# A change to a kernel

A Trainium2 kernel in raw Bass. Each change is traced through the code before it is run; then its result is given, and at the end why.

## The inputs

From the reference program:

~~~python
D_MODEL = 1024
BATCH = 1
SEQ = 256
DEPTH = 1
ATTN_HEADS = 8
HEAD_DIM = 64
ATTN_W = ATTN_HEADS * HEAD_DIM
MOBA_BLOCK = 256
MOBA_TOPK = 3
Q_CHUNK = 64
POOL_GROUPS = 4
POOL_GROUP_W = 128
POOL_W = POOL_GROUPS * POOL_GROUP_W
POOL_WINDOWS = (2, 4, 8, 16)
NUM_BUCKETS = 32
MAX_DISTANCE = 128
D_FF = 2816
CONV_W = 3
EPS = 1e-6
IN_W = 3 * ATTN_W + POOL_W + 2 * D_MODEL
DEPTH_2 = 2
N_MIXERS = 2
A_Q_HEADS = D_MODEL // HEAD_DIM
A_KV_HEADS = A_Q_HEADS // 4
A_GROUP = A_Q_HEADS // A_KV_HEADS
WINDOW = 128
B_HEADS = D_MODEL // HEAD_DIM
BLOCK = 128
REL_BUCKETS = 32
REL_MAX_DIST = 128
FORGET_BIAS_INIT = 2.0
N_A_LAYERS = (DEPTH_2 + 1) // 2
N_B_LAYERS = DEPTH_2 // 2
A_IN = (A_Q_HEADS + 2 * A_KV_HEADS) * HEAD_DIM
B_IN = 3 * B_HEADS * HEAD_DIM + B_HEADS
_drawn_inputs = setup_inputs
def setup_inputs(seed=0):
    out = dict(first_inputs(seed))
    for name, value in second_inputs(seed + 1).items():
        if name != "x":
            out[name + "_2"] = value
    return out
def setup_inputs(seed=0):
    import zlib
    import numpy as np
    out = dict(_drawn_inputs(seed))
    spreads = {}
    factors = {'ada_b': 3.575,
     'norm1_g': 8.0,
     'q_norm_g': 8.0,
     'k_norm_g': 8.0,
     'rel_bias': 8.0,
     'pool_scale': 8.0,
     'w_branch_attn': 6.409,
     'norm2_g': 8.0,
     'conv_b': 8.0,
     'norm_g_2': 7.436,
     'swa_q_g_2': 8.0,
     'swa_k_g_2': 8.0,
     'swa_sink_2': 64.0,
     'fox_b_f_2': 28.769,
     'fox_q_g_2': 8.0,
     'fox_k_g_2': 8.0}
    for name, (base, spread) in spreads.items():
        noise = np.random.default_rng([zlib.crc32(name.encode()), seed]).standard_normal(out[name].shape)
        drawn = base * np.exp(spread * noise) if base else spread * noise
        out[name] = __import__('jax').numpy.asarray(drawn.astype(out[name].dtype))
    for name, factor in factors.items():
        out[name] = (out[name] * factor).astype(out[name].dtype)
    return out
~~~

## The kernel

This version passes the check below. Parts that the changes do not touch are left out, as marked.

~~~python
from contextlib import ExitStack
import numpy as np
import concourse.bass as bass
from concourse import mybir
F32 = mybir.dt.float32
F32R = mybir.dt.float32r
ALU = mybir.AluOpType
ACT = mybir.ActivationFunctionType
P = 128
D = 1024
T = 256
KD = D // P
FF = 2816
HD = 64
UNIT = 2048
CW = 256
NS = 5
FIT = FF // CW
EPS = 1e-6
NEG = -1e30
LOWEST = -3e38
KINDS = ["moba", "conv", "ffn", "swa", "ffn", "ffn", "fox", "ffn"]
NST = len(KINDS)
# ... lines 24 to 26 left out
PLAIN_NO = [sum(k == "ffn" for k in KINDS[:s]) for s in range(NST)]
HEADS = {"moba": 8, "swa": 16, "fox": 16}
HEAD0 = [sum(HEADS.get(k, 0) for k in KINDS[:s]) for s in range(NST)]
OUT_UNITS = {"moba": 20, "swa": 6, "fox": 12}
BLOCKS = {"moba": [1, 0, 2], "swa": [2, 0, 1], "fox": [2, 0, 4, 3, 1, 5]}
NORMED = {"moba": [(0, 0), (0, 1), (1, 0), (1, 1)],
# ... lines 33 to 39 left out
ROWS_FROM = {"swa": 8, "fox": 16}
ROWS_STEP = {"swa": (3, 3, 2), "fox": (7, 7, 6, 6, 8, 6, 0, 4, 4)}
PARTS = [(0, 0), (1, 0), (0, 1), (1, 1), (2, 0), (2, 1)]
PRO_CHUNKS = 4
PIECES = 4
CHUNKS_IN = [6, 6, 12, 0, 9, 9, 0, 2]
ATTENTIONS = [s for s, k in enumerate(KINDS) if k in HEADS]
# ... lines 47 to 80 left out
C_ADAB2, C_CONVB, C_PSCALE, C_GAIN = (128, 256), 200, 244, 248
# ... lines 82 to 91 left out
def build(nc, a, consts, buckets, out):
    ctx = ExitStack()
    with ctx:
        def sb(name, shape, dt=F32):
            return ctx.enter_context(nc.sbuf_tensor(name, shape, dt))
        def sem(name):
            return ctx.enter_context(nc.semaphore(name))
        hi = sb("hi", [P, NS, UNIT], F32R)
# ... lines 100 to 126 stand in the diff
        mask = sb("mask", [P, 2 * P])
        inverses = sb("inverses", [P, 64])
        ones = sb("ones", [P, P])
        f_w = sb("f_w", [P, KD, 16])
        f_hi = sb("f_hi", [P, 2 * KD, 16], F32R)
        f_lo = sb("f_lo", [P, 2 * KD, 16], F32R)
        gate = sb("gate", [P, D])
        c_act = sb("c_act", [P, 16])
        modc = sb("modc", [P, NST, 24])
        acol = sb("acol", [P, NST, 8])
        pro_cols = sb("pro_cols", [P, 2, 2, 4])
        rms = sb("rms", [P, 2, 5])
        eps = sb("eps", [P, 1])
        stat = sb("stat", [P, 3, 8])
        sink = sb("sink", [P, 16])
# ... lines 142 to 144 left out
        rel = sb("rel", [64, 24])
        banks = [ctx.enter_context(nc.psum_tensor(f"bank{b}", [P, 512], F32)) for b in range(8)]
        A, G, M, S = banks[0:4], banks[4:6], banks[6], banks[7]
        P_of = [work[:, 386 * n:386 * n + 386] for n in range(3)]
        PT_of = [work[:, 1158 + 384 * n:1542 + 384 * n] for n in range(2)]
        FIRST, SECOND = slice(0, P), slice(P + 1, P + 1 + T)
        hid_hi = o_hi[:, 0:6, :].rearrange("p (a b) t -> p a b t", a=3)
        hid_lo = o_lo[:, 0:6, :].rearrange("p (a b) t -> p a b t", a=3)
        cv = QT[:, 0:4, :]
        y = QT[:, 4:8, :].rearrange("p (a b) t -> p a (b t)", a=2)
        sil = KT[:, 0:4, :].rearrange("p (a b) t -> p a b t", a=2)
        prod = KT[:, 4:6, :]
        pool_w = KT[:, 4:6, :].rearrange("p a (b c) -> p (a b) c", b=2)
        rows = TB[:, 0:2, :].rearrange("p a (b c) -> p (a b) c", b=2)
        tables = tn[0:33, 0:3, :].rearrange("p a b -> p (a b)")
# ... lines 160 to 166 stand in the diff
            flat(V[:, :, :]), flat(QT[:, :, :]), flat(TB[:, 8:16, :]),
            ada[:, :, :, :].rearrange("p a b c -> p (a b c)")]
        def piece_slot(n):
# ... lines 170 to 173 left out
        def piece_of(n):
            q, _ = piece_slot(n)
            return ada[:, q, :, :] if q < 2 else V[:, q - 2, :].rearrange("p (a b) -> p a b", a=2)
# ... lines 177 to 183 stand in the diff
        rows_full, small_full, x_full = sem("rows_full"), sem("small_full"), sem("x_full")
        c_full, c_turned = sem("c_full"), sem("c_turned")
        rows_clear = sem("rows_clear")
        bias_out, bias_in = sem("bias_out"), sem("bias_in")
# ... lines 188 to 193 left out
        pro_step, pro_turned, pro_added = sem("pro_step"), sem("pro_turned"), sem("pro_added")
        ada_step, ada_used, mod_ready, acol_ready = sem("ada_step"), sem("ada_used"), sem("mod_ready"), sem("acol_ready")
        col_added = sem("col_added")
        gate_turned, gate_ready = sem("gate_turned"), sem("gate_ready")
        acc_done, y_ready, x_ready = sem("acc_done"), sem("y_ready"), sem("x_ready")
# ... lines 199 to 205 left out
        hid_turned = sem("hid_turned")
# ... lines 207 to 209 left out
        p_ready, sig_ready = sem("p_ready"), sem("sig_ready")
        prod_done, bsq_ready, bsum_done = sem("prod_done"), sem("bsq_ready"), sem("bsum_done")
        bstd_ready, brs_ready, bn_ready = sem("bstd_ready"), sem("brs_ready"), sem("bn_ready")
# ... lines 213 to 219 stand in the diff
        ptc_done, pv_done = sem("ptc_done"), sem("pv_done")
        ohi_done, olo_done = sem("ohi_done"), sem("olo_done")
        pool_step, pool_ready, pw_done = sem("pool_step"), sem("pool_ready"), sem("pw_done")
# ... lines 223 to 225 left out
        def wide_bank(u):
            return G[u % 2] if u < 8 else (G[0], G[1], S)[(u - 8) % 3]
        def conv_bank(j, half):
            return G[half] if j else A[2 + half]
        def product_bank(s, b, t):
            if b < 2:
                return A[2 + b] if t else G[b]
            if KINDS[s] == "fox":
                return S if (b, t) == (5, 1) else (G[0], G[1], M)[(2 * (b - 2) + t) % 3]
            return G[t]
        def logit_bank(h):
            return (A if h < SWITCH else G)[h % 2]
        def turn_bank(h):
            return A[2] if h < SWITCH else S
        def value_bank(h):
# ... lines 241 to 258 stand in the diff
        def hid_count(s, j):
            return FIT * FFN_NO[s] + j + 1
        def gu_bank(j, t):
# ... lines 262 to 264 left out
        def ada_columns(c):
            s, part, half = chunk_of(c)
            if s < 2:
                src, first = all_rows(a["ada_w"][0]), 3 * D * s
            else:
                l, stage = divmod(s - 2, 3)
                src, first = all_rows(a["ada_w_2"][l]), 3 * D * stage
            first += D * part + 512 * half
            return src[:, :, first:first + 512]
        def unit_source(s, m):
# ... lines 275 to 289 left out
            first = OUT_UNITS[kind]
# ... lines 291 to 301 left out
        def _(sp):
# ... lines 303 to 312 left out
            def load_up(s, j, part):
                w = order_of(s, j, part)
                up, _ = ffn_weights(s)
                if KINDS[s] == "conv":
                    first = CW * j + FF * part
# ... lines 318 to 320 left out
                for g in range(2):
                    first = FF * g + CW * j
                    sp.dma_start(raw_of(w, 4)[:, :, CW * g:CW * (g + 1)],
                                 all_rows(up)[:, 4 * part:4 * part + 4, first:first + CW]).then_inc(raw_full[w % NS], 16)
# ... lines 325 to 344 left out
            for t in range(2):
                for h in range(2):
                    sp.wait_ge(x_ready, 4 * (NST - 1) + 2 * t + h + 1)
# ... lines 348 to 351 left out
        def _(pool):
# ... lines 353 to 360 left out
            over_partitions = lambda ap: bass.AP(tensor=ap.tensor, offset=ap.offset, ap=[[0, P], [1, 16]])
            pool.dma_start(sink[:, :], over_partitions(a["swa_sink_2"][0:1, :])).then_inc(small_full, 16)
            pool.dma_start(fb[:, :], a["fox_b_f_2"].rearrange("a h -> h a")).then_inc(small_full, 16)
            def by_distance(n, heads):
                src = bass.AP(tensor=scratch.tensor, offset=scratch.offset + n * 16 * 384,
# ... lines 366 to 374 stand in the diff
                    slot, _ = piece_slot(n)
                    if n < 2:
                        pool.wait_ge(pro_step, KD + 1)
# ... lines 378 to 388 stand in the diff
                pool.wait_ge(nsink_done, 1)
                pool.wait_ge(xt_done, 4 * s + 4)
                for h in range(HEADS[KINDS[s]]):
                    n = HEAD0[s] + h
                    if n >= 3:
# ... lines 394 to 410 stand in the diff
                pool.dma_start(scratch[n, 0:heads, :], table_rows[0:heads, n, :]).then_inc(bias_out, 16)
# ... lines 412 to 424 stand in the diff
        def _(act):
            next_hi = 0
            def split_to(w):
                nonlocal next_hi
                while next_hi <= w and next_hi < W0[-1]:
                    n = next_hi
                    act.wait_ge(raw_full[n % NS], 16 * loads_to(n))
                    nc.scalar.activation(hi[:, n % NS, :], raw[:, n % NS, :], ACT.Copy).then_inc(hi_ready, 1)
# ... lines 433 to 437 left out
            def norm_stats(b, t):
                for h in range(2):
                    n = 4 * b + 2 * t + h
                    if b:
                        act.wait_ge(x_ready, 4 * (b - 1) + 2 * t + h + 1)
# ... lines 443 to 447 left out
                    if h == 0:
                        nc.scalar.activation(rms[:, t, 2:3], rms[:, t, 0:1], ACT.Identity, bias=eps[:, 0:1],
                                             scale=1.0 / D).then_inc(half_ready, 1)
                act.wait_ge(half_ready, 2 * b + t + 1)
                nc.scalar.activation(rms[:, t, 3:4], rms[:, t, 1:2], ACT.Sqrt, bias=rms[:, t, 2:3],
                                     scale=1.0 / D).then_inc(std_ready, 1)
            def normed(b, t):
                act.wait_ge(rstd_ready, 2 * b + t + 1)
                for h in range(2):
                    nc.scalar.activation(xn(t, h), x[:, t, 512 * h:512 * (h + 1)], ACT.Copy,
                                         scale=rms[:, t, 4:5]).then_inc(xn_ready, 1)
# ... lines 459 to 490 left out
            def gate_sigmoid(r):
                split_through(0, 10 + r)
                act.wait_ge(unit_done, 9 + r)
                dst = (TB[:, 8 + 2 * r:10 + 2 * r, :] if r < 4 else
# ... lines 495 to 522 left out
            def ffn_step(s, j):
# ... lines 524 to 526 left out
                for t in range(2):
                    if t == 0:
                        act.wait_ge(gu_done, FIT * f + j + 1)
                    else:
                        act.wait_ge(unit_done, last_up + 1)
                    nc.scalar.activation(sil[:, 0, t, :], gu_bank(j, t)[:, 0:CW], ACT.Silu).then_inc(silu_ready, 1)
# ... lines 533 to 535 left out
                act.wait_ge(hid_turned, FIT * f + j + 1)
                nc.scalar.activation(hid_hi[:, j % 3, :, :].rearrange("p a b -> p (a b)"), S[:, :],
                                     ACT.Copy).then_inc(hid_hi_done, 1)
# ... lines 539 to 544 left out
            def block_square(s, e):
                b, t = NORMED[KINDS[s]][e]
                width = HD * normed_heads(s, b)
# ... lines 548 to 550 left out
                nc.scalar.activation(squares[:, e % 2, 0:width], product_bank(s, b, t)[:, 0:width],
                                     ACT.Square).then_inc(bsq_ready, 1)
            def block_root(s, e):
                act.wait_ge(bsum_done, N0[s] + e + 1)
                n = normed_heads(s, NORMED[KINDS[s]][e][0])
                nc.scalar.activation(hstd[:, e % 2, 0:n], hstd[:, e % 2, 0:n], ACT.Sqrt, bias=eps[:, 0:1],
                                     scale=1.0 / HD).then_inc(bstd_ready, 1)
            def block_roots(s, e):
                act.wait_ge(bsum_done, N0[s] + e + 2)
                nc.scalar.activation(hstd[:, :, :], hstd[:, :, :], ACT.Sqrt, bias=eps[:, 0:1],
                                     scale=1.0 / HD).then_inc(bstd_ready, 2)
            def block_evict(s, e):
# ... lines 563 to 579 stand in the diff
                st, pr = stat[:, n % 3, :], P_of[n % 3]
                act.wait_ge(am_done, n + 1)
                first, second = FIRST, SECOND
                if KINDS[s] == "swa":
                    act.wait_ge(sink_set, h + 1)
                    first, second = slice(0, P + 1), slice(P + 1, P + 2 + T)
                nc.scalar.activation(pr[:, first], pr[:, first], ACT.Exp, bias=st[:, 2:3], scale=-1.0, accum_out=st[:, 4:5])
                nc.scalar.activation(pr[:, second], pr[:, second], ACT.Exp, bias=st[:, 3:4], scale=-1.0,
                                     accum_out=st[:, 5:6]).then_inc(exp_done, 1)
            def pt_copy(s, h):
                n = HEAD0[s] + h
# ... lines 591 to 593 left out
                dst = PT_of[n % 2].rearrange("p (a b) -> p a b", a=3)
                if KINDS[s] != "fox":
                    dst = dst[:, :, ::-1]
                nc.scalar.activation(dst, turn_bank(h)[:, 0:384].rearrange("p (a b) -> p a b", a=3),
                                     ACT.Copy).then_inc(ptc_done, 1)
            def out_hi(s, pair):
                n = HEAD0[s] // 2 + pair
                act.wait_ge(pv_done, 2 * n + 2)
                nc.scalar.activation(o_hi[:, pair, :], value_bank(2 * pair), ACT.Copy).then_inc(ohi_done, 1)
# ... lines 603 to 612 left out
            nc.scalar.activation(c_act[:, :], S[:, 0:16], ACT.Silu).then_inc(c_done, 1)
# ... lines 614 to 622 left out
            ]:
                act.dma_start(rows[first:first + src.shape[0], tile, :], src).then_inc(rows_full, 16)
            for n, name in enumerate(["q_norm_g", "k_norm_g", "swa_q_g_2", "swa_k_g_2", "fox_q_g_2", "fox_k_g_2"]):
                for c in range(2):
                    act.dma_start(rows[120 + n:121 + n, 1, HD * c:HD * (c + 1)], a[name][0:1, :]).then_inc(rows_full, 16)
# ... lines 628 to 634 left out
            nc.scalar.activation(cols[:, :], G[0][:, :], ACT.Copy).then_inc(cols_done, 1)
# ... lines 636 to 646 left out
            nc.scalar.activation(f_hi[:, 0:KD, :], f_w[:, :, :], ACT.Copy).then_inc(f_hi_done, 1)
            for s, kind in enumerate(KINDS):
# ... lines 649 to 657 left out
                elif kind == "moba":
# ... lines 659 to 678 left out
                    for t in range(HEADS[kind] + 3):
                        attention_exps(s, t)
                        attention_outs(s, t)
# ... lines 682 to 688 stand in the diff
                            gate_sigmoid(t - 8)
                    for r in range(3, 8):
                        if r == 7:
# ... lines 692 to 694 left out
                        if r == 5:
                            for g in range(4):
                                act.wait_ge(pw_done, g // 2 * 2 + 2)
                                nc.scalar.activation(sq[:, g, :], A[g // 2][:, T * (g % 2):T * (g % 2 + 1)], ACT.Copy,
                                                     scale=cols[:, C_PSCALE + g:C_PSCALE + g + 1]).then_inc(ps_ready, 1)
# ... lines 700 to 702 left out
                elif kind == "swa":
# ... lines 704 to 780 left out
        def _(dve):
# ... lines 782 to 785 left out
            def ada_op(c, k, src):
                acc = ada_sum[:, c % 3, :]
                col = (0 if chunk_of(c)[0] < 2 else 8) + k
                before = 8 * (c - PRO_CHUNKS)
# ... lines 790 to 797 left out
            def pieces(count):
                nonlocal next_piece
                for _ in range(count):
                    n = next_piece
                    c, q = PRO_CHUNKS + n // PIECES, n % PIECES
                    slot, count_to = piece_slot(n)
# ... lines 804 to 807 left out
            def columns(count):
                nonlocal next_mod
                for _ in range(count):
# ... lines 811 to 820 left out
                    if part == 1:
                        gain = (C_N1, C_N2)[s] if s < 2 else C_NG2 + 8 * (s - 2)
# ... lines 823 to 857 left out
            def split_h(b, t, halves=(0, 1)):
                for h in halves:
                    n = 4 * b + 2 * t + h + 1
                    dve.wait_ge(hf_ready, n)
                    dst = slice(4 * h, 4 * h + 4), slice(P * t, P * (t + 1))
# ... lines 863 to 931 left out
            def block_norm(s, e):
# ... lines 933 to 939 left out
                by, src, dst = hstd[:, e % 2, 0:n], product_bank(s, b, t)[:, 0:HD * n], std[:, e % 2, :]
                if n == 8:
                    src, dst = (ap.rearrange("p (a b) -> p a b", b=HD) for ap in (src, dst))
                    nc.vector.tensor_tensor(dst, src, by.unsqueeze(2).to_broadcast([P, 8, HD]), ALU.mult).then_inc(bn_ready, 1)
                else:
                    dve.wait_ge(v_ready, V0[s] + t + 1)
                    src = src.rearrange("p (a b) -> p a b", b=HD).unsqueeze(2).to_broadcast([P, 4, 2, HD])
                    by = by.unsqueeze(2).unsqueeze(3).to_broadcast([P, 4, 2, HD])
                    nc.vector.tensor_tensor(dst.rearrange("p (a c b) -> p a c b", a=4, c=2), src, by,
                                            ALU.mult).then_inc(bn_ready, 1)
            def max_of(s, h):
                kind = KINDS[s]
                n = HEAD0[s] + h
                st, pr, L = stat[:, n % 3, :], P_of[n % 3], logit_bank(h)
                b0, b1 = (mask[:, P:2 * P], mask[:, :]) if kind == "fox" else (TB[:, h, P:2 * P], TB[:, h, :])
                most = nsink[:, h:h + 1] if kind == "swa" else -LOWEST
                dve.wait_ge(qk_done, n + 1)
# ... lines 957 to 959 left out
                nc.vector.tensor_tensor_reduce(pr[:, SECOND], L[:, P:384], b1, -1.0, most, ALU.add, ALU.min,
                                               st[:, 3:4]).then_inc(am_done, 1)
            def normalise(s, h):
# ... lines 963 to 968 left out
                nc.vector.tensor_scalar(pr[:, SECOND], pr[:, SECOND], st[:, 5:6], None, ALU.mult).then_inc(nm_done, 1)
            def out_lo(s, pair):
                n = HEAD0[s] // 2 + pair
                dve.wait_ge(ohi_done, n + 1)
                nc.vector.tensor_tensor(o_lo[:, pair, :], value_bank(2 * pair), o_hi[:, pair, :].bitcast(F32),
                                        ALU.subtract).then_inc(olo_done, 1)
# ... lines 975 to 988 left out
                ins.then_inc(pool_step, 1)
                dve.wait_ge(pool_step, pool_steps)
            def pool_branch(g):
# ... lines 992 to 998 stand in the diff
                    nxt = sq[:, n % 2, :]
                    nc.vector.tensor_copy(nxt[:, 0:shift], have[:, 0:shift])
                    step(nc.vector.tensor_tensor(nxt[:, shift:T], have[:, shift:T], have[:, 0:T - shift], ALU.add))
                    have, shift, n = nxt, 2 * shift, n + 1
                mean = sq[:, 2, 0:16]
                step(nc.vector.tensor_tensor(mean, have[:, 0:16], inverses[:, 16 * g:16 * (g + 1)], ALU.mult))
                dst = std[:, g // 2, T * (g % 2):T * (g % 2 + 1)]
                nc.vector.tensor_tensor(dst[:, 0:16], mean, src[:, 0:16], ALU.subtract)
                nc.vector.scalar_tensor_tensor(dst[:, 16:T], in0=have[:, 16:T], scalar=1.0 / w, in1=src[:, 16:T],
                                               op0=ALU.mult, op1=ALU.subtract).then_inc(pool_ready, 1)
            def merge(half, splits):
# ... lines 1010 to 1012 left out
                ma = lambda n: work[:, 1024 * (n % 2):1024 * (n % 2) + 512]
# ... lines 1014 to 1017 left out
                for n in pair:
                    nc.vector.tensor_tensor(ma(n), A[n % 2][:, :], flat(TB[:, 8 + 2 * n:10 + 2 * n, :]),
                                            ALU.mult).then_inc(merge_a, 1)
                split_through(0, splits)
                dve.wait_ge(unit_done, base + 18 + 2 * half)
                for n in pair:
                    gate_p = (QT if n < 2 else KT)[:, 4 + 2 * (n % 2):6 + 2 * (n % 2), :]
                    nc.vector.tensor_tensor(mb(n), A[2 + n % 2][:, :], flat(gate_p), ALU.mult).then_inc(merge_b, 1)
# ... lines 1026 to 1031 left out
                for n in pair:
                    dve.wait_ge(merge_hi, n + 1)
                    nc.vector.tensor_tensor(flat(h_lo[:, 2 * n:2 * n + 2, :]), ma(n),
                                            flat(h_hi[:, 2 * n:2 * n + 2, :]).bitcast(F32), ALU.subtract).then_inc(merged, 1)
# ... lines 1036 to 1042 left out
            def pro_half(h):
                by_half = lambda ap: ap.rearrange("p (a b c) -> p a b c", a=2, b=2)[:, :, h, :]
                dve.wait_ge(pro_full[KD - 1], 16)
                dve.wait_ge(pro_step, KD - 1)
# ... lines 1047 to 1088 left out
            for s, kind in enumerate(KINDS):
# ... lines 1090 to 1098 left out
                elif kind == "moba":
# ... lines 1100 to 1123 left out
                    for r in range(8):
# ... lines 1125 to 1127 left out
                        if r == 6:
# ... lines 1129 to 1134 left out
                            nc.vector.tensor_tensor(pl, pm, ph.bitcast(F32), ALU.subtract).then_inc(pool_split, 1)
# ... lines 1136 to 1141 left out
                elif kind == "swa":
                    nc.vector.tensor_scalar(nsink[:, :], sink[:, :], -1.0, None, ALU.mult).then_inc(nsink_done, 1)
# ... lines 1144 to 1153 left out
                    dve.wait_ge(bias_in, 32)
# ... lines 1155 to 1164 left out
                else:
# ... lines 1166 to 1170 left out
                    nc.vector.tensor_scalar(fz[:, 0, :], A[0][0:16, 0:T], fb[:, 0:1], None, ALU.add).then_inc(fz_ready, 1)
                    dve.wait_ge(fz_ready, 1)
                    nc.vector.scalar_tensor_tensor(fz[:, 1, :], in0=fz[:, 0, :], scalar=-1.0, in1=fz[:, 0, :],
                                                   op0=ALU.mult, op1=ALU.min).then_inc(fz_ready, 1)
                    split_through(s, 4)
                    dve.wait_ge(f_ln, 1)
                    nc.vector.scalar_tensor_tensor(fz[:, 4, :], in0=fz[:, 0, :], scalar=0.0, in1=fz[:, 3, :],
                                                   op0=ALU.min, op1=ALU.subtract).then_inc(lf_ready, 1)
                    dve.wait_ge(lf_ready, 1)
                    nc.vector.tensor_tensor_scan(fz[:, 5, :], ones[0:16, 0:1].to_broadcast([16, T]), fz[:, 4, :], 0.0,
# ... lines 1181 to 1193 stand in the diff
                    split_through(s, 5)
                    block_sums(s, 3)
                    block_norm(s, 3)
                    split_through(s, 7)
                    for t in range(HEADS[kind] + 3):
# ... lines 1199 to 1203 left out
                        elif t in (8, 9, 11, 13, 17):
# ... lines 1205 to 1212 left out
        def _(pe):
            mm = nc.tensor.matmul
# ... lines 1215 to 1285 left out
            def last_downs(s):
                last = FIT - 1
# ... lines 1288 to 1401 left out
            def block_rows(s, b, t, first, last):
                kind = KINDS[s]
                bank = product_bank(s, b, t)
                for k in range(first, last):
# ... lines 1406 to 1410 left out
                    if k == 0 and b >= 2:
                        r = 2 * (b - 2) + t
                        before = (t, 0) if b == 2 else (2 + (r - 3) // 2, (r - 3) % 2)
# ... lines 1414 to 1416 left out
                        elif r == 7:
                            pe.wait_ge(bk_ready, N0[s] + len(NORMED[kind]))
                        elif before in NORMED[kind]:
                            pe.wait_ge(bn_ready, N0[s] + NORMED[kind].index(before) + 1)
                        if r not in (2, 7) and before in VALUES[kind]:
                            pe.wait_ge(v_ready, V0[s] + VALUES[kind].index(before) + 1)
# ... lines 1423 to 1431 left out
            def turn_block(s, e):
                pe.wait_ge(bn_ready, N0[s] + e + 1)
                if e:
                    pe.wait_ge(bk_ready, N0[s] + e)
                for i in range(4):
                    ins = nc.tensor.transpose(S[:, P * i:P * (i + 1)], std[:, e % 2, P * i:P * (i + 1)], ident[:, :])
                ins.then_inc(bt_done, 1)
            def step_rows(s, t):
                kind = KINDS[s]
                first = ROWS_FROM[kind] + sum(ROWS_STEP[kind][:t])
                for r in range(first, first + sum(ROWS_STEP[kind][t:t + 1])):
                    n = r // KD
                    block_rows(s, 2 + n // 2, n % 2, r % KD, r % KD + 1)
            def logits(s, h):
# ... lines 1446 to 1469 stand in the diff
                if n:
                    pe.wait_ge(ptc_done, n)
                if h == SWITCH and KINDS[s] == "fox":
                    pe.wait_ge(v_ready, V0[s] + 4)
                for c in range(3):
                    first = P * c + int(c > 0)
                    ins = nc.tensor.transpose(turn_bank(h)[:, P * c:P * (c + 1)], P_of[n % 3][:, first:first + P], ident[:, :])
                ins.then_inc(tr_done, 1)
            def values(s, h):
                kind = KINDS[s]
                n = HEAD0[s] + h
# ... lines 1481 to 1483 left out
                    pe.wait_ge(olo_done, pair)
                if h == 0:
                    pe.wait_ge(v_ready, V0[s] + 2)
# ... lines 1487 to 1498 stand in the diff
                if t == 0:
                    logits(s, 0)
                if t + 1 < nh:
                    logits(s, t + 1)
                if KINDS[s] != "moba":
# ... lines 1504 to 1510 left out
            def step_out(s, o, t):
# ... lines 1512 to 1514 left out
                pe.wait_ge(olo_done, HEAD0[s] // 2 + max(2 * o + 2, SWITCH // 2 if t else 0))
                if o == 0:
                    pe.wait_ge(am_done, HEAD0[s] + SWITCH)
# ... lines 1518 to 1525 left out
            def steps(s, turns):
                kind = KINDS[s]
                for t in range(HEADS[kind] + 3):
                    if t == 0:
                        pe.wait_ge(bk_ready, N0[s] + 4)
# ... lines 1531 to 1559 left out
            def out_units(s, xh, xl):
                first = W0[s] + OUT_UNITS[KINDS[s]]
# ... lines 1562 to 1588 left out
            for h in range(2):
                for part in range(2):
# ... lines 1591 to 1594 left out
                    for i in range(4):
                        first = D * part + 512 * h + P * i
# ... lines 1597 to 1706 left out
def kernel(**inputs):
# ... lines 1708 to 1711 left out
    for name, value in {**inputs, "constants": constants(), "bucket_tables": bucket_tables()}.items():
        value = np.ascontiguousarray(value)
# ... lines 1714 to 1719 left out
~~~

## The check

Each version is built for the chip and then run in the instruction-level simulator with its race detector on. The run must end, and the outputs must be finite and agree with the reference within bounds. A version can fail by a data race, a semaphore race, a deadlock, NaN or inf, wrong values, a read of memory that it has not written, or a refusal by the build. The simulator fills memory that was never written with NaN and refuses most reads of bytes that still belong to an earlier tile.

## Change 1, to the kernel above

~~~diff
--- before.py
+++ after.py
@@ -100,27 +100,30 @@
         lo_base = nc.sbuf_base
         lo = sb("lo", [P, NS, UNIT], F32R)
         raw = nc.alloc_sbuf_tensor_at("raw", [P, NS, UNIT], F32, offset=lo_base)
-        ada = sb("ada", [P, 2, 2, 512])
         ada_sum = sb("ada_sum", [P, 3, 512])
         x = sb("x", [P, 2, D])
         h_hi = sb("h_hi", [P, KD, T], F32R)
         h_lo = sb("h_lo", [P, KD, T], F32R)
+        q_base = nc.sbuf_base
         QT = sb("QT", [P, 8, T])
         KT = sb("KT", [P, 8, T])
+        q_rows = nc.alloc_sbuf_tensor_at("q_rows", [P, 16, T], F32, offset=q_base)
+        v_base = nc.sbuf_base
         V = sb("V", [P, 2, D])
+        ada = sb("ada", [P, 2, 2, 512])
+        VP = nc.alloc_sbuf_tensor_at("VP", [P, 2, 1536], F32, offset=v_base)
         o_base = nc.sbuf_base
         o_hi = sb("o_hi", [P, 8, T], F32R)
         pro_sum = nc.alloc_sbuf_tensor_at("pro_sum", [P, 2048], F32, offset=o_base)
+        p_in = nc.alloc_sbuf_tensor_at("p_in", [P, 2, 512], F32, offset=o_base + 16 * T)
         o_lo = sb("o_lo", [P, 8, T], F32R)
-        tb_base = nc.sbuf_base
         TB = sb("TB", [P, 16, T])
-        f_rows = nc.alloc_sbuf_tensor_at("f_rows", [P, 16, T], F32R, offset=tb_base)
         sq = sb("sq", [P, 4, T])
         std = sb("std", [P, 2, 512])
         hstd = sb("hstd", [P, 2, 8])
         tn_base = nc.sbuf_base
         tn = sb("tn", [P, 4, T])
-        f_parts = nc.alloc_sbuf_tensor_at("f_parts", [16, 4, T], F32R, offset=tn_base)
+        f_parts = nc.alloc_sbuf_tensor_at("f_parts", [16, 2, T], F32, offset=tn_base)
         work = sb("work", [P, 2048])
         cols = sb("cols", [P, 512])
         ident = sb("ident", [P, P])
@@ -160,7 +163,7 @@
         table_rows = KT[0:16, 0:3, :].rearrange("p a b -> p (a b)").rearrange("p (a b) -> p a b", a=2)
         c_rows = std[0:16, 0, 0:P]
         hf = tn[:, :, :].rearrange("p a (b c) -> p (a b) c", b=2)
-        fz = ada[0:16, :, :, :].rearrange("p a b c -> p (a b c)").rearrange("p (n t) -> p n t", n=8)
+        fz = work[0:16, :].rearrange("p (n t) -> p n t", n=8)
         squares = sq[:, :, :].rearrange("p (a b) c -> p a (b c)", a=2)
         flat = lambda ap: ap.rearrange("p a b -> p (a b)")
         pro = [raw[:, n, :] for n in range(1, 5)] + [
@@ -177,7 +180,7 @@
         def xn(t, h):
             return work[:, D * t + 512 * h:D * t + 512 * (h + 1)]
         scratch = nc.dram_tensor("bias_by_distance", (2, 16, 384), F32).ap()
-        scratch_f = nc.dram_tensor("forget_rows", (4, 16, T), F32R).ap()
+        scratch_f = nc.dram_tensor("forget_rows", (2, 16, T), F32).ap()
         raw_full = [sem(f"raw_full{n}") for n in range(NS)]
         pro_full = [sem(f"pro_full{n}") for n in range(8)]
         ada_full = [sem(f"ada_full{n}") for n in range(4)]
@@ -213,7 +216,7 @@
         bt_done, bk_ready = sem("bt_done"), sem("bk_ready")
         fl_done, fz_ready, f_exp, f_ln = sem("fl_done"), sem("fz_ready"), sem("f_exp"), sem("f_ln")
         lf_ready, cum_done, nft_ready = sem("lf_ready"), sem("cum_done"), sem("nft_ready")
-        rows_ones = sem("rows_ones")
+        pads_set = sem("pads_set")
         qk_done, am_done, exp_done = sem("qk_done"), sem("am_done"), sem("exp_done")
         den_ready, nm_done, tr_done = sem("den_ready"), sem("nm_done"), sem("tr_done")
         nsink_done, sink_set = sem("nsink_done"), sem("sink_set")
@@ -241,18 +244,40 @@
             return (A[3] if h < SWITCH else M)[:, 0:T]
         def normed_heads(s, b):
             return 4 if KINDS[s] == "swa" and b == 0 else 8
+        def key_of(s, h):
+            if KINDS[s] == "moba":
+                return QT[:, 4 + h // 2, :] if h % 2 else KT[:, h // 2, :]
+            if KINDS[s] == "swa":
+                return KT[:, h // 4, :] if h % 2 else KT[:, 4 + h // 4, :]
+            return TB[:, h, :]
+        def query_of(s, h):
+            return q_rows[:, h, :] if KINDS[s] == "fox" else QT[:, h // 2, :]
+        def value_of(s, h, t):
+            width = 1536 if KINDS[s] == "fox" else 768
+            of_tile = VP[:, :, :].rearrange("p a b -> p (a b)")[:, width * t:width * (t + 1)]
+            if KINDS[s] == "swa":
+                first = 192 * (h // 4) + (0 if h % 2 else HD)
+            else:
+                first = 192 * (h // 2) + (HD if h % 2 else 0)
+            return of_tile[:, first:first + P]
+        def value_blocks(s, t):
+            width = 1536 if KINDS[s] == "fox" else 768
+            of_tile = VP[:, :, :].rearrange("p a b -> p (a b)")[:, width * t:width * (t + 1)]
+            return of_tile.rearrange("p (a c b) -> p a c b", c=3, b=HD)
         def normed_to(s, b, t):
             kind = KINDS[s]
+            both, low, high = slice(0, P), slice(0, HD), slice(HD, P)
+            at = slice(P * t, P * (t + 1))
+            if kind == "fox":
+                dst, gain = (TB, 5) if b % 3 == 0 else (q_rows, 4)
+                n = 8 * (b // 3)
+                return [(low, dst[low, n:n + 8:2, at]), (high, dst[high, n + 1:n + 8:2, at])], C_GAIN + gain
+            if b:
+                n, gain = (0, 0) if kind == "moba" else (4 * (b - 1), 2)
+                return [(both, QT[:, n:n + 4, at][:, :, ::-1])], C_GAIN + gain
             if kind == "moba":
-                dst, n, gain = (KT, 0, 1) if b == 0 else (QT, 0, 0)
-            elif kind == "swa":
-                dst, n, gain = (KT, 1, 3) if b == 0 else (QT, b - 1, 2)
-            else:
-                dst, n, gain = (KT, b // 3, 5) if b % 3 == 0 else (QT, b // 3, 4)
-            dst = dst[:, 4 * n:4 * n + 4, P * t:P * (t + 1)]
-            if kind != "fox" and b:
-                dst = dst[:, :, ::-1]
-            return dst, C_GAIN + gain
+                return [(low, KT[low, 0:4, at]), (high, QT[high, 4:8, at])], C_GAIN + 1
+            return [(low, KT[low, 4:8, at]), (high, KT[high, 0:4, at])], C_GAIN + 3
         def loads_to(w):
             two = [W0[s] + u for s in range(NST) if KINDS[s] == "ffn" for u in range(3 * FIT) if FFN_ORDER[u][1] < 2]
             return w // NS + 1 + sum(u <= w and u % NS == w % NS for u in two)
@@ -366,9 +391,9 @@
                               ap=[[1, P], [384, heads], [1, T]])
                 pool.dma_start(TB[:, 0:heads, :], src).then_inc(bias_in, 16)
             next_piece = 0
-            def load_pieces(stages):
+            def load_pieces(stages, most=PIECES * sum(CHUNKS_IN)):
                 nonlocal next_piece
-                last = PIECES * sum(CHUNKS_IN[:stages])
+                last = min(PIECES * sum(CHUNKS_IN[:stages]), most)
                 while next_piece < last:
                     n = next_piece
                     c, q = PRO_CHUNKS + n // PIECES, n % PIECES
@@ -378,11 +403,9 @@
                     else:
                         earlier = n - 2 if n < RING_FROM + 4 else n - 4
                         pool.wait_ge(ada_step, 2 * (earlier + 1))
-                    if slot >= 2:
-                        before = sum(n >= PIECES * sum(CHUNKS_IN[:s + 1]) for s in ATTENTIONS)
+                    before = sum(n >= PIECES * sum(CHUNKS_IN[:s + 1]) for s in ATTENTIONS)
+                    if slot >= 2 or before == 3:
                         pool.wait_ge(pv_done, (8, 24, 40)[before - 1])
-                        if before == 1:
-                            pool.wait_ge(pool_ready, 4)
                     pool.dma_start(piece_of(n), ada_columns(c)[:, 2 * q:2 * q + 2, :]).then_inc(ada_full[slot], 16)
                     next_piece += 1
             def sinks(s):
@@ -394,17 +417,46 @@
                         pool.wait_ge(tr_done, n - 2)
                     nc.gpsimd.tensor_copy(P_of[n % 3][:, P:P + 2 + T:T + 1],
                                           nsink[:, h:h + 1].to_broadcast([P, 2])).then_inc(sink_set, 1)
+            def pad(n, ap, value):
+                if n:
+                    pool.wait_ge(pads_set, n)
+                nc.gpsimd.memset(ap, value).then_inc(pads_set, 1)
+            def first_pads():
+                pool.wait_ge(pro_step, KD + 1)
+                pad(0, KT[HD:P, 0:4, :], 0.0)
+                pad(1, QT[0:HD, 4:8, :], 0.0)
+                for t in range(2):
+                    pad(2 + t, value_blocks(0, t)[:, :, 1, :], 0.0)
+            def second_pads(s):
+                pool.wait_ge(hid_turned, FIT * (PLAIN_NO[s - 1] + 1))
+                pad(4, KT[HD:P, 4:8, :], 0.0)
+                pad(5, KT[0:HD, 0:4, :], 0.0)
+                pool.wait_ge(ada_step, 2 * PIECES * sum(CHUNKS_IN[:s]))
+                for t in range(2):
+                    pad(6 + t, value_blocks(s, t)[:, 0:4, 0:3:2, :], 0.0)
+            def key_pads(s):
+                pool.wait_ge(am_done, HEAD0[s])
+                pad(8, TB[HD:P, 0:16:2, :], 0.0)
+                pad(9, TB[0:HD, 1:16:2, :], 0.0)
+                pad(10, TB[HD:HD + 1, 0:16:2, :], 1.0)
+                pad(11, TB[0:1, 1:16:2, :], 1.0)
+            def third_pads(s):
+                pool.wait_ge(hid_turned, FIT * (PLAIN_NO[s - 1] + 1))
+                pool.wait_ge(x_ready, 4 * s)
+                pad(12, q_rows[HD:P, 0:16:2, :], 1.0)
+                pad(13, q_rows[0:HD, 1:16:2, :], 1.0)
+                pool.wait_ge(ada_step, 2 * PIECES * sum(CHUNKS_IN[:s]))
+                for t in range(2):
+                    pad(14 + t, value_blocks(s, t)[:, :, 1, :], 0.0)
             def forget_rows():
-                pool.wait_ge(am_done, HEAD0[6])
-                nc.gpsimd.memset(f_rows[0:68, :, :].bitcast(F32), 1.0).then_inc(rows_ones, 1)
-                pool.wait_ge(rows_ones, 1)
-                pool.wait_ge(nft_ready, 4)
+                pool.wait_ge(pads_set, 14)
+                pool.wait_ge(nft_ready, 2)
                 pool.dma_start(scratch_f.rearrange("n h t -> h n t"), f_parts[:, :, :]).then_inc(forget_out, 16)
                 pool.wait_ge(forget_out, 16)
                 for odd in range(2):
-                    for n in range(2):
-                        pool.dma_start(f_rows[64 * odd + 2 - 2 * n:64 * odd + 4 - 2 * n, 8 - 8 * n:16 - 8 * n, :],
-                                       scratch_f[2 * n:2 * n + 2, odd:16:2, :]).then_inc(bias_in, 16)
+                    row = HD * (1 - odd)
+                    pool.dma_start(q_rows[row:row + 1, odd:16:2, :], scratch_f[0:1, odd:16:2, :]).then_inc(bias_in, 16)
+                    pool.dma_start(TB[row + 1:row + 2, odd:16:2, :], scratch_f[1:2, odd:16:2, :]).then_inc(bias_in, 16)
             pool.wait_ge(bias_rows, 1)
             for n in range(2):
                 heads = (8, 16)[n]
@@ -412,13 +464,19 @@
             pool.wait_ge(bias_out, 32)
             pool.wait_ge(cols_done, 2)
             by_distance(0, 8)
+            load_pieces(1, 4)
+            first_pads()
             load_pieces(1)
             pool.wait_ge(merged, 4)
             load_pieces(2)
             by_distance(1, 16)
-            load_pieces(4)
+            load_pieces(4, PIECES * sum(CHUNKS_IN[:3]))
+            second_pads(3)
             sinks(3)
+            load_pieces(5)
+            key_pads(6)
             load_pieces(6)
+            third_pads(6)
             forget_rows()
             load_pieces(NST)
         @block.scalar
@@ -563,17 +621,23 @@
                 act.wait_ge(bt_done, N0[s] + e + 1)
                 if s == 0 and e == 0:
                     act.wait_ge(bias_out, 32)
-                dst, gain = normed_to(s, *NORMED[KINDS[s]][e])
-                nc.scalar.activation(dst, S[:, :].rearrange("p (a b) -> p a b", b=P), ACT.Copy,
-                                     scale=cols[:, gain:gain + 1]).then_inc(bk_ready, 1)
+                parts, gain = normed_to(s, *NORMED[KINDS[s]][e])
+                for rows_of, dst in parts:
+                    ins = nc.scalar.activation(dst, S[rows_of, :].rearrange("p (a b) -> p a b", b=P), ACT.Copy,
+                                               scale=cols[rows_of, gain:gain + 1])
+                ins.then_inc(bk_ready, 1)
             def block_values(s, v):
                 kind = KINDS[s]
                 b, t = VALUES[kind][v]
                 product_wait(s, b, t)
                 if s and v == 0:
                     act.wait_ge(ada_step, 2 * PIECES * sum(CHUNKS_IN[:s]))
-                src, dst = ((product_bank(s, b, t)[:, CW:2 * CW], V[:, t, 0:CW]) if kind == "swa" else
-                            (product_bank(s, b, t)[:, :], V[:, t, 512 * (v // 2):512 * (v // 2 + 1)]))
+                if kind == "swa":
+                    src = product_bank(s, b, t)[:, CW:2 * CW].rearrange("p (a b) -> p a b", b=HD)
+                    dst = value_blocks(s, t)[:, 0:4, 1, :]
+                else:
+                    src = product_bank(s, b, t)[:, :].rearrange("p (a c b) -> p a c b", c=2, b=HD)
+                    dst = value_blocks(s, t)[:, 4 * (v // 2):4 * (v // 2) + 4, 0:3:2, :]
                 nc.scalar.activation(dst, src, ACT.Copy).then_inc(v_ready, 1)
             def exps(s, h):
                 n = HEAD0[s] + h
@@ -682,7 +746,7 @@
                         if t in (2, 4):
                             i = (t - 2) // 2
                             act.wait_ge(unit_done, base + 7 + i)
-                            nc.scalar.activation(V[:, i, 512:1024], wide_bank(6 + i)[:, :], ACT.Copy).then_inc(p_ready, 1)
+                            nc.scalar.activation(p_in[:, i, :], wide_bank(6 + i)[:, :], ACT.Copy).then_inc(p_ready, 1)
                         if t in (1, 3, 5, 7):
                             split_through(s, 9 + (t - 1) // 2)
                         if t >= 8:
@@ -992,7 +1056,7 @@
                 w = WINDOWS[g]
                 if g:
                     dve.wait_ge(pool_ready, g)
-                src = V[:, g // 2, 512 + T * (g % 2):512 + T * (g % 2 + 1)]
+                src = p_in[:, g // 2, T * (g % 2):T * (g % 2 + 1)]
                 have, shift = src, 1
                 n = 0
                 while shift < w:
@@ -1181,13 +1245,7 @@
                                                  ALU.mult, ALU.add).then_inc(cum_done, 1)
                     dve.wait_ge(cum_done, 1)
                     nc.vector.tensor_copy(f_parts[:, 0, :], fz[:, 5, :]).then_inc(nft_ready, 1)
-                    dve.wait_ge(nft_ready, 1)
-                    nc.vector.tensor_tensor(f_parts[:, 1, :], fz[:, 5, :], f_parts[:, 0, :].bitcast(F32),
-                                            ALU.subtract).then_inc(nft_ready, 1)
-                    nc.vector.tensor_scalar(f_parts[:, 2, :], f_parts[:, 0, :].bitcast(F32), -1.0, None,
-                                            ALU.mult).then_inc(nft_ready, 1)
-                    dve.wait_ge(nft_ready, 2)
-                    nc.vector.tensor_scalar(f_parts[:, 3, :], f_parts[:, 1, :].bitcast(F32), -1.0, None,
+                    nc.vector.tensor_scalar(f_parts[:, 1, :], fz[:, 5, :], -1.0, None,
                                             ALU.mult).then_inc(nft_ready, 1)
                     block_sums(s, 2)
                     block_norm(s, 2)
@@ -1446,24 +1504,17 @@
                 n = HEAD0[s] + h
                 if n >= 2:
                     pe.wait_ge(am_done, n - 1)
+                if h == 0:
+                    pe.wait_ge(pads_set, {"moba": 4, "swa": 8, "fox": 16}[KINDS[s]])
                 if h == 0 and KINDS[s] == "fox":
                     pe.wait_ge(bias_in, 96)
                 if h == SWITCH:
                     pe.wait_ge(bk_ready, N0[s] + len(NORMED[KINDS[s]]))
                 if h == SWITCH and KINDS[s] == "fox":
                     pe.wait_ge(v_ready, V0[s] + 3)
-                L, row = logit_bank(h), HD * (h % 2)
-                q = QT[row:row + HD, h // 2, :]
-                k = (KT[row:row + HD, 4 + h // 4, :] if KINDS[s] == "swa" else KT[row:row + HD, h // 2, :])
-                if KINDS[s] != "fox":
-                    mm(L[:, 0:P], q[:, 0:P], k[:, 0:P], start=True, stop=True)
-                    mm(L[:, P:384], q[:, P:T], k, start=True, stop=True).then_inc(qk_done, 1)
-                    return
-                f_q, f_k = f_rows[row:row + 4, 8 + h // 2, :], f_rows[row:row + 4, h // 2, :]
-                mm(L[:, 0:P], q[:, 0:P], k[:, 0:P], start=True, stop=False, skip_group_check=True)
-                mm(L[:, 0:P], f_q[:, 0:P], f_k[:, 0:P], start=False, stop=True, skip_group_check=True)
-                mm(L[:, P:384], q[:, P:T], k, start=False, stop=False, skip_group_check=True)
-                mm(L[:, P:384], f_q[:, P:T], f_k, start=False, stop=True, skip_group_check=True).then_inc(qk_done, 1)
+                L, q, k = logit_bank(h), query_of(s, h), key_of(s, h)
+                mm(L[:, 0:P], q[:, 0:P], k[:, 0:P], start=True, stop=True)
+                mm(L[:, P:384], q[:, P:T], k, start=True, stop=True).then_inc(qk_done, 1)
             def turn(s, h):
                 n = HEAD0[s] + h
                 pe.wait_ge(nm_done, n + 1)
@@ -1487,12 +1538,10 @@
                 if h == SWITCH:
                     pe.wait_ge(mod_ready, reduced)
                     pe.wait_ge(gate_ready, turned)
-                v = h // 4 if kind == "swa" else h
-                row = HD * (h % 2)
+                odd = h % 2 == 1
                 Z, pt = value_bank(h), PT_of[n % 2]
-                mm(Z[row:row + HD, 0:T], V[:, 0, HD * v:HD * (v + 1)], pt[:, 0:T], start=True, stop=False,
-                   skip_group_check=True)
-                mm(Z[row:row + HD, P:T], V[:, 1, HD * v:HD * (v + 1)], pt[:, T:384], start=False, stop=True,
+                mm(Z[:, 0:T], value_of(s, h, 0), pt[:, 0:T], start=not odd, stop=False, skip_group_check=True)
+                mm(Z[:, P:T], value_of(s, h, 1), pt[:, T:384], start=False, stop=odd,
                    skip_group_check=True).then_inc(pv_done, 1)
             def attention_step(s, t, block=None):
                 nh = HEADS[KINDS[s]]
~~~

### Trace

1. Hunks in order.
 - Allocation: `ada` moves behind `V`. New aliases are `q_rows` (QT+KT), `VP` (V and part of ada) and `p_in` (upper o_hi). `f_rows` goes and `f_parts` shrinks.
 - `fz` moves from `ada` to `work`.
 - `scratch_f` becomes (2,16,T) F32.
 - `rows_ones` becomes `pads_set`.
 - New `key_of`, `query_of`, `value_of`, `value_blocks`; `normed_to` returns parts.
 - Pool: `load_pieces` cap, new waits, the pad functions, `forget_rows`, new order.
 - ACT: two-part `block_evict`, `block_values` layout, `p_in` eviction.
 - DVE: `src` is `p_in`; two `f_parts`.
 - PE: full-height logits; values with 128 output rows.

2. Sizes of the aliases. `QT` and `KT` are 2048 floats each, so `q_rows` (4096) covers both exactly. `V` and `ada` are 2048 each; `VP` is 3072, hence all of V and `ada[:, 0]`. `p_in` starts at `o_base + 16 * T` = +4096 bytes, which is o_hi slot 4, and holds 4096 bytes, so slots 4 to 7. Moba has 8 heads, so pairs 0 to 3 write slots 0 to 3 only. Total space does not grow.

3. Moba logits: do 128 rows give one head? For h=0, `KT[:, 0, :]` has head 0 low and the `KT[HD:P, 0:4]` zeros high. For h=7, `QT[:, 7, :]` has head 7 high and zeros low. The query `QT[:, 3, :]` holds heads 6 and 7, all rows written. The product keeps one head, and nothing unwritten meets a zero.

4. Swa: DVE duplicates each key head twice (`[P, 4, 2, HD]`), so a transposed block carries the same head in both halves. The evict puts low into KT 4:8 and high into KT 0:4; pads 4 and 5 fill the complements. Heads 0 and 15 read KT 4 and KT 3: groups 0 and 3, correct. Query slots are 0:4 for b=1 and 4:8 for b=2, as before.

5. Fox: for an even head the low rows hold data. Query rows 64.. are 1.0 except row 64, which is F. Key rows 64.. are 0 except row 64, which is 1, and row 65, which is -F. The sum is q.k + F_q - F_k. Odd heads mirror it with rows 0 and 1. `dst[high, n + 1:n + 8:2, at]` at n=8 names 9, 11, 13, 15: four slots for four blocks. Four DMAs add 64 to the earlier 32, meeting `bias_in, 96`.

6. Values. Moba and fox blocks are [even, 0, odd]; h=1 reads from offset 64, giving [0, odd]. Swa blocks are [0, v, 0]; even reads from 64, odd from 0. Fox h=15, tile 1: first is 192*7+64=1408, +128 = 1536, exactly the width. Eviction `4 * (v // 2)` keeps the old half selection.

7. Does the odd head destroy the even one in PSUM? Even starts with `start=not odd` over 0:T of all four quadrants, and later writes accumulate. The Trainium skill says that a start clears the written bits of the bank in the quadrants it touches, so the odd head with no start adds zeros to even rows. A start by another matmul in that bank between the two heads would break this. For fox, M serves block rows, whose steps end at t=8; other uses of M lie partly in omitted lines, with `mod_ready, reduced` and `gate_ready, turned` awaited at SWITCH. Reading waits for `pv_done, 2 * n + 2`, after the odd head.

8. Pads against old contents. `first_pads` waits `pro_step, KD + 1`, the count under which pieces overwrite `ada`, the last prologue buffer. KT's table rows lie on partitions 0:16 while the pad covers 64:128; the low evict waits `bias_out, 32`. `second_pads` waits hid_turned 11*(1+0)=11; with f counting plain stages, all FFN-2 turns have read `prod`, so `sil` is finished too. The line defining f is omitted; the existence of `PLAIN_NO` agrees with it. `third_pads` waits 33 and x_ready 24, so `y` is consumed.

9. Pieces over VP. Attention boundaries are pieces 24, 96 and 168. Moba and swa use 1536 floats, inside slots 2 and 3; pieces from 24 and from 96 there wait pv_done 8 and 24. Fox also covers slot 0: `slot >= 2 or before == 3` makes every piece from 168 wait pv_done 40. On the other side the pads and first values wait ada_step 192 or 336, all earlier pieces consumed. The removed `pool_ready, 4` guarded V's upper half, now in `p_in`.

10. Can Pool stall? Before `first_pads` it loads four pieces; n=3 waits ada_step 4, so pieces 0 and 1 must be consumed before logits get pads_set 4. DVE's stage-0 calls to `pieces` before its first `max_of` are omitted, so this is neither shown nor refuted. `load_pieces(4, 96)` equals its former bound. `load_pieces(5)` reaches 132, then `key_pads` waits am_done 24, already behind swa; `load_pieces(6)` follows stages 4 and 5. `pad(n)` waits n, a strict count to 16, and `forget_rows` needs 14. No printed cycle.

11. `fz` on `work`: could xn still be read there? The forget product needs transposed h from all of xn, and PE precedes it in program order. The last reader of `fz[:, 5, :]` is DVE's second `f_parts` op, before `max_of` on the same queue; ACT's PT write follows tr_done after nm_done. Both `f_parts` ops read only fz behind `cum_done`, so the dropped nft waits are not needed.

12. `p_in`: pool branches read it after p_ready by the existing wait pattern. Their results pass to pw_done before the pooled split, and conv's hidden writes come later still. In `block_evict` the increment sits on the second of two in-order ACT instructions; the Trainium skill calls that queue strict FIFO. Partition starts 0 and 64 match between S, the gain column and the destination.

13. Operands: Pool only memsets SBUF; the patterns have at most four dims; fp32 matmuls have both operands at partition 0. Moba's gate writes into QT 4:8 begin with r at least 4, after the t loop (r up to 2 there), when all qk are finished.

14. No fault follows from printed lines. The riskiest new access is fox values in `ada[:, 0]`, closed by `if slot >= 2 or before == 3:` and the ada_step wait. The remaining doubt is the four-piece prefetch ahead of `first_pads` and hidden PSUM neighbours of the pair accumulation. The forecast is a pass.

Verdict before the run: it passes the check (chance of passing: 73 in 100).

### Result

The version passed the check. It also gave the right result on a Trainium2 chip.

## Why change 1 passed

A near version failed with a data race:

~~~text
RaceCondition: Serialization hazard (Pool instruction with Q7 core 0 writing SBUF partitions 64-79 then Pool instruction with Q7 core 4 writing SBUF partitions 64-79): the earlier instruction is Pool instruction #21 and engine Pool is only synchronized with Pool instructions through #4 when the current instruction issues; two Q7 cores both reading, or both writing, the same 16 SBUF partitions at the same time can corrupt data and hang the Pool engine (seen on trn2 hardware). Make the Pool engine wait for the earlier instruction's completion before it issues the current one.
Earlier instruction:
[cut]
~~~

From that version to this one:

~~~diff
--- before.py
+++ after.py
@@ -418,32 +418,35 @@
                     nc.gpsimd.tensor_copy(P_of[n % 3][:, P:P + 2 + T:T + 1],
                                           nsink[:, h:h + 1].to_broadcast([P, 2])).then_inc(sink_set, 1)
+            def pad(n, ap, value):
+                if n:
+                    pool.wait_ge(pads_set, n)
+                nc.gpsimd.memset(ap, value).then_inc(pads_set, 1)
             def first_pads():
                 pool.wait_ge(pro_step, KD + 1)
-                nc.gpsimd.memset(KT[HD:P, 0:4, :], 0.0).then_inc(pads_set, 1)
-                nc.gpsimd.memset(QT[0:HD, 4:8, :], 0.0).then_inc(pads_set, 1)
+                pad(0, KT[HD:P, 0:4, :], 0.0)
+                pad(1, QT[0:HD, 4:8, :], 0.0)
                 for t in range(2):
-                    nc.gpsimd.memset(value_blocks(0, t)[:, :, 1, :], 0.0).then_inc(pads_set, 1)
+                    pad(2 + t, value_blocks(0, t)[:, :, 1, :], 0.0)
             def second_pads(s):
                 pool.wait_ge(hid_turned, FIT * (PLAIN_NO[s - 1] + 1))
-                nc.gpsimd.memset(KT[HD:P, 4:8, :], 0.0).then_inc(pads_set, 1)
-                nc.gpsimd.memset(KT[0:HD, 0:4, :], 0.0).then_inc(pads_set, 1)
+                pad(4, KT[HD:P, 4:8, :], 0.0)
+                pad(5, KT[0:HD, 0:4, :], 0.0)
                 pool.wait_ge(ada_step, 2 * PIECES * sum(CHUNKS_IN[:s]))
                 for t in range(2):
-                    nc.gpsimd.memset(value_blocks(s, t)[:, 0:4, 0:3:2, :], 0.0).then_inc(pads_set, 1)
+                    pad(6 + t, value_blocks(s, t)[:, 0:4, 0:3:2, :], 0.0)
             def key_pads(s):
                 pool.wait_ge(am_done, HEAD0[s])
-                nc.gpsimd.memset(TB[HD:P, 0:16:2, :], 0.0).then_inc(pads_set, 1)
-                nc.gpsimd.memset(TB[0:HD, 1:16:2, :], 0.0).then_inc(pads_set, 1)
-                pool.wait_ge(pads_set, 10)
-                nc.gpsimd.memset(TB[HD:HD + 1, 0:16:2, :], 1.0).then_inc(pads_set, 1)
-                nc.gpsimd.memset(TB[0:1, 1:16:2, :], 1.0).then_inc(pads_set, 1)
+                pad(8, TB[HD:P, 0:16:2, :], 0.0)
+                pad(9, TB[0:HD, 1:16:2, :], 0.0)
+                pad(10, TB[HD:HD + 1, 0:16:2, :], 1.0)
+                pad(11, TB[0:1, 1:16:2, :], 1.0)
             def third_pads(s):
                 pool.wait_ge(hid_turned, FIT * (PLAIN_NO[s - 1] + 1))
                 pool.wait_ge(x_ready, 4 * s)
-                nc.gpsimd.memset(q_rows[HD:P, 0:16:2, :], 1.0).then_inc(pads_set, 1)
-                nc.gpsimd.memset(q_rows[0:HD, 1:16:2, :], 1.0).then_inc(pads_set, 1)
+                pad(12, q_rows[HD:P, 0:16:2, :], 1.0)
+                pad(13, q_rows[0:HD, 1:16:2, :], 1.0)
                 pool.wait_ge(ada_step, 2 * PIECES * sum(CHUNKS_IN[:s]))
                 for t in range(2):
-                    nc.gpsimd.memset(value_blocks(s, t)[:, :, 1, :], 0.0).then_inc(pads_set, 1)
+                    pad(14 + t, value_blocks(s, t)[:, :, 1, :], 0.0)
             def forget_rows():
                 pool.wait_ge(pads_set, 14)
~~~

The easiest break is Pool following itself. The settled rule counts Q7 cores from the operand's start partition, and two cores writing the same 16 partitions at the same time is a real trn2 hazard; the message states the same.

A memset of `KT[HD:P, ...]` starts at 64, so its core 0 writes partitions 64-79. A memset of `value_blocks(...)` spans all 128 partitions from 0, so its core 4 writes 64-79. The near version issued these with only increments of `pads_set` and no wait on that semaphore between them. Its message names exactly cores 0 and 4 on 64-79. The likely pair is `pad(0, KT[HD:P, 0:4, :], 0.0)` and a value memset of `first_pads`; #21 is not matched to a printed line, and other pads have the same shape. The near version on a chip: not run.

In the passing version `pool.wait_ge(pads_set, n)` makes each pad wait for all earlier ones, since exactly `n` increments precede `pad(n)`.

One seam lies outside that count: `sinks(3)` writes from partition 0 and `pad(8)` starts at 64. `load_pieces(5)` stands between them. Its pieces 96 to 131 with `slot >= 2` wait for `pv_done` 24, and the swa exps before that waited for `sink_set`, up to 16.

The trace in hindsight. Step 10 comes nearest: "`pad(n)` waits n, a strict count to 16" is right, but it serves there only to exclude a cycle. No step asks which Q7 cores write the same partitions, so the main risk closed unexamined.

Step 13 is false at "Pool only memsets SBUF": Pool also runs `nc.gpsimd.tensor_copy` in `sinks`, beside its DMAs, and that copy is the other neighbour to check before `pad(8)`.

The recounts hold: pieces 24, 96, 168; `hid_turned` 11 and 33; `ada_step` 192 and 336; `bias_in` 32 + 64 = 96.

Step 10's `ada_step` 4 for n=3 rests on unprinted `RING_FROM`. Steps 7, 8, 11 and 12 lean partly on left-out lines. The pass settles step 14's two doubts for this run: the prefetch did not stall, and the pair accumulation came out right.

To carry over. When memsets or copies with different start partitions are added on Pool, count the Q7 cores from each operand's start partition, and where two cores meet on the same 16 partitions find the completion wait between the two instructions, including the seam to older Pool compute.
